# A change to a kernel

A Trainium2 kernel in raw Bass. Each change is traced through the code before it is run; then its result is given, and at the end why.

## The inputs

From the reference program:

~~~python
D_MODEL = 1024
BATCH = 1
SEQ = 256
DEPTH = 2
N_MIXERS = 2
N_CONV_LAYERS = (DEPTH + 1) // 2
N_ATTN_LAYERS = DEPTH // 2
N_HEADS = 16
HEAD_DIM = D_MODEL // N_HEADS
MOBA_BLOCK = 256
MOBA_TOP_K = 3
Q_CHUNK = 64
CONV_WIDTH = 31
D_FF = 4 * D_MODEL
N_MOD = 6
EPS = 1e-6
GRID_W = 64
CTX_LEN = 256
CHUNK = 128
A_WIDTH = 2 * D_MODEL
A_GROUPS = 8
A_GW = A_WIDTH // A_GROUPS
HEAD_DIM_2 = 64
N_HEADS_2 = D_MODEL // HEAD_DIM_2
N_KV_HEADS = N_HEADS_2 // 4
GQA_GROUP = N_HEADS_2 // N_KV_HEADS
B_WIDTH = N_HEADS_2 * HEAD_DIM_2
KV_WIDTH = N_KV_HEADS * HEAD_DIM_2
WINDOW = 128
ATT_BLOCK = 128
BAND = ATT_BLOCK + 2 * WINDOW
ROPE_AXIS_DIM = HEAD_DIM_2 // 2
ROPE_BASE = 10000.0
LN_EPS = 1e-5
NEG_INF = -1e30
_drawn_inputs = setup_inputs
def setup_inputs(seed=0):
    out = dict(first_inputs(seed))
    for name, value in second_inputs(seed + 1).items():
        if name != "x":
            out[name + "_2"] = value
    return out
def setup_inputs(seed=0):
    import zlib
    import numpy as np
    out = dict(_drawn_inputs(seed))
    spreads = {}
    factors = {'conv_b_in': 8.0,
     'conv_dw_b': 7.645,
     'conv_ln_b': 8.0,
     'conv_b_out': 8.0,
     'attn_q_norm_g': 8.0,
     'attn_k_norm_g': 6.382,
     'ctx_2': 8.0,
     'c_ctx_2': 4.108,
     'ada_b_2': 8.0,
     'ln_b_2': 4.027,
     'a_ln_g_2': 8.0,
     'a_ln_b_2': 8.0,
     'a_b_s_2': 8.0,
     'b_w_in_2': 2.703,
     'b_sink_2': 64.0,
     'b_w_out_2': 2.768}
    for name, (base, spread) in spreads.items():
        noise = np.random.default_rng([zlib.crc32(name.encode()), seed]).standard_normal(out[name].shape)
        drawn = base * np.exp(spread * noise) if base else spread * noise
        out[name] = __import__('jax').numpy.asarray(drawn.astype(out[name].dtype))
    for name, factor in factors.items():
        out[name] = (out[name] * factor).astype(out[name].dtype)
    return out
~~~

## The kernel

This version passes the check below. Parts that the changes do not touch are left out, as marked.

~~~python
import math
from contextlib import ExitStack
import numpy as np
import concourse.bass as bass
from concourse import mybir
P = 128
D = 1024
KT = D // P
T = 256
UC = 256
UNIT = KT * UC
RING = 4
SPLITS = 2
PAIRS = 3
HEADS = 16
DH = D // HEADS
TAPS = 31
PAD = TAPS - 1
ALPHA = math.sqrt(2.0)
EPS = 1e-6
LN_EPS = 1e-5
NEG = -1e30
SCALE = 1.0 / math.sqrt(DH)
# ... lines 24 to 27 left out
AX = mybir.AxisListType.X
# ... lines 29 to 31 left out
UNITS = []
# ... lines 33 to 38 left out
QKV = len(UNITS)
UNITS += [("q", j) for j in range(4)] + [("k", j) for j in range(4)] + [("v", j) for j in range(4)]
WO = len(UNITS)
# ... lines 42 to 102 left out
DRAINED = []
# ... lines 104 to 117 left out
SET = [KT * i for i in range(12)]
# ... lines 119 to 129 left out
for _name, _k in (
    ("ada_b", 96), ("ada_b_2", 48), ("mix_g", 16), ("mlp_g", 16),
    ("conv_b_in", 16), ("conv_dw", TAPS * 8), ("conv_dw_b", 8), ("conv_ln_g", 8), ("conv_ln_b", 8),
    ("conv_b_out", 8), ("qn_g", 1), ("kn_g", 1), ("ln_g_2", 16), ("ln_b_2", 16), ("a_ln_g", 16),
    ("a_ln_b", 16), ("sink", HEADS),
):
    COLS[_name] = _c
    _c += _k
NCOL = _c
CONV_PE = 4
CONV_EARLY = 6
DIAGS = 30
DIAG_GROUP = 10
# ... lines 143 to 149 stand in the diff
    _c += _k
NCONST = _c
RESIDENT = CONST["alibi"]
def f_index(w):
    return sum(1 for u in UNITS[:w] if u[0] == "w1")
def head_of(k, off):
    return 4 * (2 * (k // 4) + off) + k % 4
def build(nc, stream, cols_in, cond_in, const_in, x_in, ctx_in, ws_in, bs_in, out):
    with ExitStack() as ctx:
        def sb(name, shape, dt=F32):
            return ctx.enter_context(nc.sbuf_tensor(name, shape, dt))
        def sem(name):
            return ctx.enter_context(nc.semaphore(name))
# ... lines 163 to 165 left out
        X = sb("X", [P, KT, T])
        C = sb("C", [P, KT, T])
        XH = sb("XH", [P, KT, 2 * T], F32R)
        XL = sb("XL", [P, KT, 2 * T], F32R)
        FH = sb("FH", [P, 2 * KT * T], F32R)
        FL = sb("FL", [P, 2 * KT * T], F32R)
        V = sb("V", [P, 8192])
        HT = sb("HT", [P, KT * T])
        cond = sb("cond", [P, 2, D])
        dot = sb("dot", [P, 2, 2, KT])
        EV = sb("EV", [P, 2, 2 * T])
        WS = sb("WS", [P, 8, P])
        BS = sb("BS", [P, 8, P])
        SM = sb("SM", [P, 2, 2 * T])
        RR = sb("RR", [P, 2, P])
        col = sb("col", [P, NCOL])
# ... lines 182 to 188 stand in the diff
        shift3 = sb("shift3", [P, 2, KT])
        mod1 = sb("mod1", [P, 12, KT])
        mod2 = sb("mod2", [P, 6, 2, KT])
        gate_b = sb("gate_b", [P, KT])
        rows = sb("rows", [P, 3, T])
        bst = sb("bst", [P, 4, 8, 6])
        mv = sb("mv", [P, 4, 2])
        vr = sb("vr", [P, 4])
        sm = sb("sm", [P, 3, 12])
        prod = ctx.enter_context(nc.psum_tensor("prod", [P, PAIRS, 1024], F32))
        misc = ctx.enter_context(nc.psum_tensor("misc", [P, 2, 512], F32))
        def stat_rows(n):
            if n == 6:
                return GX[:, 0:T], GX[:, T:2 * T], GX[:, 2 * T:3 * T], misc[:, 1, :]
            return rows[:, 0, :], rows[:, 1, :], rows[:, 2, :], misc[:, 0, :]
# ... lines 204 to 215 stand in the diff
        def cl(name, i=0, n=1):
            return col[:, COLS[name] + i:COLS[name] + i + n]
        U = V[:, 0:KT * (T + PAD)].rearrange("p (k t) -> p k t", k=KT)
        CV = V[:, 2304:2304 + 2048].rearrange("p (k t) -> p k t", k=KT)
        TS = V[:, 4352:4352 + 2048].rearrange("p (k t) -> p k t", k=KT)
        DG = V[:, 4352:4352 + DIAGS * P].rearrange("p (n c) -> p n c", n=DIAGS)
        Q = V[:, 0:2048].rearrange("p (k t) -> p k t", k=KT)
        K1 = V[:, 2048:4096].rearrange("p (k t) -> p k t", k=KT)
        V1 = V[:, 4096:6144].rearrange("p (t c) -> p t c", t=2)
        VA = V[:, :].rearrange("p (t c) -> p t c", t=4)
# ... lines 226 to 231 left out
        ROPED = [(Q[:, 2 * j:2 * j + 2, :], Q_hi[:, 2 * j:2 * j + 2, :], Q_lo[:, 2 * j:2 * j + 2, :])
# ... lines 233 to 236 left out
        H = HT[:, :].rearrange("p (k t) -> p k t", k=KT)
        GU = [HT[:, 0:1024], GX[:, :]]
        TZ = HT[:, 1024:2048]
        RSB = EV[:, :, :].rearrange("p a (b c) -> p (a b) c", c=P)
        F_hi = FH[:, :].rearrange("p (b k t) -> p b k t", b=2, k=KT)
        F_lo = FL[:, :].rearrange("p (b k t) -> p b k t", b=2, k=KT)
        G_hi = FH[:, :].rearrange("p (k t) -> p k t", k=KT)
        G_lo = FL[:, :].rearrange("p (k t) -> p k t", k=KT)
# ... lines 245 to 252 stand in the diff
        params_loaded = sem("params_loaded")
        x_loaded = sem("x_loaded")
        ctx_loaded = sem("ctx_loaded")
        tables_loaded = sem("tables_loaded")
# ... lines 257 to 260 left out
        unit_done = sem("unit_done")
# ... lines 262 to 276 left out
        acts_hi = sem("acts_hi")
        acts_lo = sem("acts_lo")
        x_updated = sem("x_updated")
        drained = {"act": sem("drained_act"), "dve": sem("drained_dve"), "x": x_updated}
# ... lines 281 to 292 left out
        y_ready = sem("y_ready")
        f_hi = sem("f_hi")
        f_sq = sem("f_sq")
        f_lo = sem("f_lo")
# ... lines 297 to 315 stand in the diff
        v_stats = sem("v_stats")
        v_prep = sem("v_prep")
        v_rstd = sem("v_rstd")
        v_normed = sem("v_normed")
# ... lines 320 to 384 left out
        def _(act):
            A = nc.scalar.activation
# ... lines 387 to 419 left out
            def drain(w):
# ... lines 421 to 426 left out
                if kind == "conv_g":
                    j = u[1]
                    for i in range(2):
                        if j >= 1:
                            act.wait_ge(drained["dve"], DRAINED[w - 2][1])
                        A(EV[:, j % 2, i * T:(i + 1) * T], tiles(w, T)[:, i, :], ACT.Tanh,
                          bias=half_b[:, 2 * j + i:2 * j + i + 1], scale=0.5).then_inc(gate_tanh, 1)
                elif kind == "conv_out":
# ... lines 435 to 438 left out
                    for i in range(2):
# ... lines 440 to 442 left out
                        ins = A(e[:, i * T:(i + 1) * T], tiles(w, T)[:, i, :], ACT.Identity,
                                bias=gate_b[:, k:k + 1], scale=mod1[:, 2, k:k + 1])
# ... lines 445 to 455 left out
                elif kind in ("q", "k"):
                    j = u[1]
                    dst, sq = (Q, H) if kind == "q" else (K1, C)
# ... lines 459 to 477 left out
                elif kind == "a_z":
# ... lines 479 to 481 left out
                    A(TZ, pair(w), ACT.Tanh, scale=0.5).then_inc(g_act, 1)
# ... lines 483 to 485 left out
                    A(G_hi[:, 2 * (j % 4):2 * (j % 4) + 2, :], GU[j % 2].rearrange("p (i t) -> p i t", i=2),
                      ACT.Copy).then_inc(g_hi, 1)
                elif kind == "b_k":
                    A(K2[:, :, :], tiles(w, 2 * T), ACT.Copy).then_inc(drained["act"], 1)
                elif kind == "b_v":
                    A(V2[:, :, :], pair(w).rearrange("p (t c) -> p t c", t=4), ACT.Copy)\
                        .then_inc(drained["act"], 1)
                elif kind == "b_q":
                    j = u[1]
                    A(Q[:, 2 * j:2 * j + 2, :], tiles(w, T), ACT.Copy).then_inc(drained["act"], 1)
                elif kind == "b_z":
                    j = u[1]
                    if j >= 2:
                        act.wait_ge(drained["dve"], DRAINED[UNITS.index(("b_z", j - 2))][1])
                    A(EV[:, j % 2, :].rearrange("p (i t) -> p i t", i=2), tiles(w, T), ACT.Tanh, scale=0.5)\
                        .then_inc(z_tanh, 1)
                    if j >= 1:
                        roped_tiles_hi(j - 1, j if j < 3 else 4)
                n, j = LAST_UPDATE.get(w, (5, 0))
                if n in (2, 3, 4):
# ... lines 506 to 536 stand in the diff
                    act.wait_ge(roped, 3 * (n + 1))
                    A(hi, src, ACT.Copy).then_inc(roped_hi, 1)
            def attention_2():
                roped_tiles_hi(4, 5)
                for p in range(HEADS + 5):
                    if p < HEADS:
                        b = p % 3
                        for off in range(2):
                            act.wait_ge(pair_max, 2 * p + off + 1)
                            act.wait_ge(sink_set, 2 * p + off + 1)
                            A(S2[off][:, b, :], S2[off][:, b, :], ACT.Exp, bias=sm[:, b, off:off + 1],
                              scale=-1.0, accum_out=sm[:, b, 2 + off:3 + off]).then_inc(pair_exp, 1)
                    if 2 <= p < HEADS + 2:
                        h = p - 2
                        for off in range(2):
                            act.wait_ge(pair_turned, 2 * h + off + 1)
                            A(PT2[:, off, h % 2, :], prod[:, 2, 512 * off:512 * (off + 1)], ACT.Copy)\
                                .then_inc(pair_copied, 1)
                    if p >= 6 and p % 2 == 0:
                        k = (p - 6) // 2
                        act.wait_ge(o_gated, k + 1)
                        A(XH[:, k, 0:T], H[:, k, :], ACT.Copy).then_inc(acts_hi, 1)
# ... lines 559 to 611 left out
            for s in range(NW + 2):
# ... lines 613 to 627 left out
                if s in (MIX_B + 7, MIX_B + 8):
                    for k in range(4 * (s - (MIX_B + 7)), 4 * (s - (MIX_B + 6))):
                        act.wait_ge(x_restored, k + 1)
                        A(X[:, k, :], X[:, k, :], ACT.Identity, bias=half_b[:, 16 + k:17 + k],
                          scale=ALPHA).then_inc(x_scaled, 1)
# ... lines 633 to 639 left out
                if s == CTX_AT + 4:
                    act.wait_ge(acts_lo, SET[7])
                    A(C[:, :, :], C[:, :, :], ACT.Copy, scale=ALPHA).then_inc(x_scaled, 1)
# ... lines 643 to 649 left out
            squares(7, X, H, lambda k: act.wait_ge(centred, 24 + k + 1))
            rstd(7)
            for k in range(KT):
                act.wait_ge(h_scaled, 72 + k + 1)
                A(H[:, k, :], H[:, k, :], ACT.Identity, bias=cl("ln_b_2", 8 + k)).then_inc(h_final, 1)
        @block.gpsimd
        def _(pool):
            scale = nc.gpsimd.tensor_scalar
            def set_sink(p):
                for off in range(2):
                    h = head_of(p // 2, off)
                    scale(S2[off][:, p % 3, 512:513], cl("sink", h), -1.0, None, ALU.mult)\
# ... lines 662 to 667 stand in the diff
                set_sink(p)
            for p in range(HEADS):
                pool.wait_ge(pair_inverse, p + 1)
                m = S2[1][:, p % 3, 0:512]
                scale(m, m, sm[:, p % 3, 5:6], None, ALU.mult).then_inc(scaled_pool, 1)
# ... lines 673 to 675 left out
        def _(dve):
            vec = nc.vector
            stt, ts, tt = vec.scalar_tensor_tensor, vec.tensor_scalar, vec.tensor_tensor
            count = {"x": 0, "mod": 0, "dots": 0}
            def split_lo(w):
                n = WHERE[w]
                dve.wait_ge(weight_hi, w + 1)
                tt(w_lo[:, w % SPLITS, :, :].rearrange("p k c -> p (k c)"), raw[:, n % RING, :],
                   w_hi[:, w % SPLITS, :, :].rearrange("p k c -> p (k c)").bitcast(F32),
                   ALU.subtract).then_inc(unit_consumed, 1)
            def silu_cond(part, c, t):
                dve.wait_ge(cond_tanh, part)
                ts(t, t, 0.5, 0.5, ALU.mult, ALU.add).then_inc(cond_ready, 1)
                dve.wait_ge(cond_ready, 2 * part - 1)
                tt(c, t, c, ALU.mult).then_inc(cond_ready, 1)
                dve.wait_ge(cond_ready, 2 * part)
            def dots(n):
# ... lines 693 to 700 left out
                for i in range(2):
                    k = 2 * quarter + i
                    w = raw[:, n % RING, i * D:(i + 1) * D]
                    if block_no == 2:
# ... lines 705 to 707 left out
                        ins = vec.tensor_tensor_reduce(w, w, cond[:, 1, :], 1.0, 0.0, ALU.mult, ALU.add,
                                                       got[:, 1, k:k + 1])
                    else:
                        ins = vec.tensor_tensor_reduce(w, w, cond[:, 0, :], 1.0, 0.0, ALU.mult, ALU.add,
# ... lines 712 to 809 left out
            def drain(w):
# ... lines 811 to 887 left out
                elif kind == "b_z":
# ... lines 889 to 892 left out
                    ts(e, e, 0.5, 0.5, ALU.mult, ALU.add).then_inc(z_half, 1)
                    dve.wait_ge(z_half, j + 1)
                    tt(SZ[:, 2 * j:2 * j + 2, :], tiles(w, T), ei, ALU.mult)\
                        .then_inc(drained["dve"], 1)
# ... lines 897 to 901 left out
            def rope(bank, dst, index):
# ... lines 903 to 906 left out
                c2 = cos_t.unsqueeze(1).broadcast_to([P, 2, T])
                tt(r, misc[:, bank, :].rearrange("p (i t) -> p i t", i=2), s2, ALU.mult)\
                    .then_inc(roped, 1)
                tt(dst, dst, c2, ALU.mult).then_inc(roped, 1)
                dve.wait_ge(roped, 3 * index + 2)
                tt(dst, dst, r, ALU.add).then_inc(roped, 1)
                dve.wait_ge(roped, 3 * index + 3)
            def roped_tiles_lo(a, b):
                for n in range(a, b):
                    src, hi, lo = ROPED[n]
# ... lines 917 to 933 stand in the diff
                    dve.wait_ge(k_prep, 1)
                    vec.reciprocal(rk, rk).then_inc(k_prep, 1)
                if w in (QKV + 9, QKV + 10):
                    for b in range(2):
                        n = 2 * (w - (QKV + 9)) + b
                        dve.wait_ge(k_spread, n + 1)
                        dst = K1[:, 2 * n:2 * n + 2, :]
                        stt(out=dst, in0=dst, scalar=gqk[:, 0:1],
                            in1=misc[:, b, :].rearrange("p (i t) -> p i t", i=2), op0=ALU.mult,
                            op1=ALU.mult).then_inc(k_final, 1)
            def norm_values():
                dve.wait_ge(v_stats, 32)
                for t in range(4):
                    vec.bn_aggr(mv[:, t, :], bst[:, t, :, :]).then_inc(v_prep, 1)
                dve.wait_ge(v_prep, 4)
                ts(vr[:, :], mv[:, :, 1], LN_EPS, None, ALU.add).then_inc(v_prep, 1)
                dve.wait_ge(v_prep, 5)
                vec.reciprocal(vr[:, :], vr[:, :]).then_inc(v_prep, 1)
# ... lines 952 to 955 left out
            def mix_values(j):
                n = 7 * j
                for i in range(2):
                    stt(out=RR[:, i, :], in0=RSB[:, j, :], scalar=cl("a_ln_b", 2 * j + i),
                        in1=BS[:, j, :], op0=ALU.mult, op1=ALU.add).then_inc(g_dve, 1)
                dve.wait_ge(g_dve, n + 2)
                dve.wait_ge(mixed, j + 1)
                for i in range(2):
                    stt(out=SM[:, i, :].rearrange("p (c q) -> p c q", c=4),
# ... lines 965 to 967 left out
                        op0=ALU.mult, op1=ALU.add).then_inc(g_dve, 1)
                dve.wait_ge(g_dve, n + 4)
                w = UNITS.index(("a_u", j))
                dve.wait_ge(drained["act"], DRAINED[w][1])
                g = GU[j % 2]
                tt(g, g, SM[:, :, :].rearrange("p i t -> p (i t)"), ALU.mult).then_inc(g_dve, 1)
            def mix_gates(j, w):
# ... lines 975 to 977 left out
                ts(TZ, TZ, 0.5, 0.5, ALU.mult, ALU.add).then_inc(g_dve, 1)
                dve.wait_ge(g_dve, n + 6)
                tt(TZ, pair(w), TZ, ALU.mult).then_inc(drained["dve"], 1)
                dve.wait_ge(drained["dve"], DRAINED[w][1])
                tt(g, g, TZ, ALU.mult).then_inc(g_dve, 1)
                dve.wait_ge(g_dve, n + 7)
                dve.wait_ge(g_hi, j + 1)
                k = 2 * (j % 4)
                tt(G_lo[:, k:k + 2, :], g.rearrange("p (i t) -> p i t", i=2),
# ... lines 987 to 1027 stand in the diff
                    if p < HEADS:
                        k, t, b = p // 2, p % 2, p % 3
                        dve.wait_ge(pair_scored, p + 1)
                        if p >= 3:
                            dve.wait_ge(pair_turned, 2 * (p - 3) + 2)
                        for off in range(2):
                            h = head_of(k, off)
                            vec.tensor_tensor_reduce(
                                S2[off][:, b, 0:512], prod[:, p % 2, 512 * off:512 * (off + 1)],
                                window[:, t, :], -SCALE, neg_sink[:, h:h + 1], ALU.add, ALU.min,
                                sm[:, b, off:off + 1]).then_inc(pair_max, 1)
                    if 1 <= p <= HEADS:
                        e = (p - 1) % 3
                        dve.wait_ge(pair_exp, 2 * p)
                        vec.reciprocal(sm[:, e, 4:6], sm[:, e, 2:4]).then_inc(pair_inverse, 1)
                        dve.wait_ge(pair_inverse, p)
                        m = S2[0][:, e, 0:512]
                        ts(m, m, sm[:, e, 4:5], None, ALU.mult).then_inc(scaled_dve, 1)
                    if p == 0:
                        roped_tiles_lo(4, 5)
                    if p >= 5 and p % 2 == 1:
                        k = (p - 5) // 2
                        dve.wait_ge(pair_out, 2 * (k + 1))
                        tt(H[:, k, :], misc[:, k % 2, 0:T], SZ[:, k, :], ALU.mult).then_inc(o_gated, 1)
# ... lines 1052 to 1056 left out
            def boundary(n):
                if n in (0, MLP0, QKV, MLP1):
                    i, s, scale, shift = {0: (0, 0, 1, 0), MLP0: (2, 2, 4, 3), QKV: (3, 3, 7, 6),
# ... lines 1060 to 1157 left out
        def _(pe):
            mm = nc.tensor.matmul
            def sum_tiles(bank, c, src, ready, which=range(KT)):
                for k in which:
                    ready(k)
                    ins = mm(misc[:, bank, c:c + T], ones, src[:, k, :], start=(k == 0),
                             stop=(k == KT - 1), skip_group_check=True)
                if k == KT - 1:
                    ins.then_inc(stat_done, 1)
# ... lines 1167 to 1180 left out
            def three(out, lhs_hi, lhs_lo, rhs_hi, rhs_lo, start, stop):
                mm(out, lhs_hi, rhs_hi, start=start, stop=False)
                mm(out, lhs_hi, rhs_lo, start=False, stop=False)
                return mm(out, lhs_lo, rhs_hi, start=False, stop=stop)
            def unit(w):
                u = UNITS[w]
                kind = u[0]
                pe.wait_ge(unit_consumed, WHERE[w] + 1)
                if w >= PAIRS:
                    who, n = DRAINED[w - PAIRS]
# ... lines 1191 to 1198 stand in the diff
                    if s is not None:
                        pe.wait_ge(acts_lo, SET[s] + k + 1)
                if kind in ("v", "a_v", "b_v"):
                    nt = 2 if kind == "v" else 4
# ... lines 1203 to 1205 left out
                    for t, k in order:
                        if t == 0:
                            ready(k)
                        ins = three(pair(w)[:, t * UC:(t + 1) * UC],
                                    XH[:, k, t * P:(t + 1) * P], XL[:, k, t * P:(t + 1) * P],
                                    wh[:, k, :], wl[:, k, :], k == 0, k == KT - 1)
                else:
# ... lines 1213 to 1224 left out
                    for i, k in order:
# ... lines 1226 to 1228 left out
                            pe.wait_ge(g_lo, 4 * (u[1] + 1))
                        ins = three(tiles(w, nt)[:, i, :], wh[:, k, P * i:P * (i + 1)],
                                    wl[:, k, P * i:P * (i + 1)], hi[:, k, 0:nt], lo[:, k, 0:nt],
                                    k == 0, k == KT - 1)
# ... lines 1233 to 1251 stand in the diff
                    ins.then_inc(k_sum, 1)
                if w in (QKV + 9, QKV + 10):
                    pe.wait_ge(k_rstd, 1)
                    for b in range(2):
                        n = 2 * (w - (QKV + 9)) + b
                        if n >= 2:
                            pe.wait_ge(k_final, n - 1)
                        for i in range(2):
                            k = 2 * n + i
                            ins = mm(misc[:, b, T * i:T * (i + 1)], spread[:, P * k:P * (k + 1)], rk,
                                     start=True, stop=True)
                        ins.then_inc(k_spread, 1)
                if (kind == "a_u" and UNITS[w][1]) or UNITS[w] == ("a_z", 0):
# ... lines 1265 to 1268 left out
                    for i in range(2):
                        for t in range(4):
                            c = UC * j + P * i
                            ins = mm(misc[:, i, P * t:P * (t + 1)], VA[:, t, c:c + P], WS[:, j, :],
                                     start=True, stop=True)
                    ins.then_inc(mixed, 1)
                if kind == "b_z":
                    j = UNITS[w][1]
                    if j == 0:
                        pe.wait_ge(drained["act"], DRAINED[MIX_B + 3][1])
                    else:
                        pe.wait_ge(roped, 3 * (j - 1) + 1)
                    mm(misc[:, 0, :], perm, Q[:, 2 * j:2 * j + 2, :], start=True, stop=True)\
                        .then_inc(turned, 1)
                    if j == 2:
                        pe.wait_ge(drained["act"], DRAINED[UNITS.index(("b_k", 0))][1])
                        mm(misc[:, 1, :], perm, K2[:, :, 0:T], start=True, stop=True)\
# ... lines 1286 to 1327 stand in the diff
                    if p < HEADS:
                        k, t = p // 2, p % 2
                        if p == 1:
                            pe.wait_ge(drained["act"], DRAINED[B_OUT - 1][1])
                        if p >= 2:
# ... lines 1333 to 1335 left out
                        for term in range(3):
                            for off in range(2):
# ... lines 1338 to 1340 left out
                                ins = mm(prod[:, p % 2, 512 * off:512 * (off + 1)], q, key,
                                         start=(term == 0), stop=(term == 2))
                        ins.then_inc(pair_scored, 1)
                    if 2 <= p < HEADS + 2:
                        h = p - 2
                        for off in range(2):
                            pe.wait_ge(scaled_pool if off else scaled_dve, h + 1)
                            if h >= 1:
                                pe.wait_ge(pair_copied, 2 * (h - 1) + off + 1)
                            for c in range(4):
                                o = 512 * off + P * c
                                ins = nc.tensor.transpose(prod[:, 2, o:o + P],
                                                          S2[off][:, h % 3, P * c:P * (c + 1)], ident)
                            ins.then_inc(pair_turned, 1)
                    if p >= 3:
# ... lines 1356 to 1360 left out
                        for c in range(4):
                            for off in range(2):
                                g = 2 * (k // 4) + off
                                ins = mm(misc[64 * off:64 * off + DH, k % 2, P * t:P * (t + 1)],
# ... lines 1365 to 1368 left out
            def boundary(n):
# ... lines 1370 to 1372 left out
                elif n == CONV_OUT:
                    pe.wait_ge(drained["dve"], DRAINED[n - 1][1])
                    for i in range(NDIAG):
# ... lines 1376 to 1378 left out
                        ins = mm(conv_bank(k), DG[:, i % DIAGS, :], U[:, k, tap:tap + T],
# ... lines 1380 to 1390 left out
                elif n == MIX_A:
                    pe.wait_ge(params_loaded, 112)
                    for g in range(2):
                        ins = mm(misc[:, g, :], ones, WS[:, 4 * g:4 * (g + 1), :], start=True, stop=True)
# ... lines 1395 to 1417 left out
def _units(f):
# ... lines 1419 to 1421 left out
    rows = np.concatenate([np.arange(DH * h, DH * (h + 1)) for h in order])
# ... lines 1423 to 1425 left out
    A = 2 * D
    for u in UNITS:
        kind, j = u[0], u[-1]
# ... lines 1429 to 1479 left out
def _constants():
    t = np.zeros((P, NCONST), np.float32)
    p = np.arange(P)
    def put(name, a):
        t[:, CONST[name]:CONST[name] + a.shape[1]] = a
    put("ident", np.eye(P))
    put("ones", np.ones((P, P)))
    put("head_ones", (p[:, None] // DH == p[None, :] // DH).astype(np.float32))
    swap = np.zeros((P, P))
    swap[p ^ 16, p] = np.where(p & 16, 1.0, -1.0)
    put("perm", swap)
    by_head, spread = np.zeros((P, KT, HEADS)), np.zeros((P, KT, P))
    for k in range(KT):
        by_head[p, k, 2 * k + p // DH] = 1.0
# ... lines 1494 to 1500 stand in the diff
    far = [np.where(np.abs(k2 - (P * b + p[:, None])) <= 128, 0.0, NEG) for b in range(2)]
    put("window", np.concatenate([far[0], np.zeros((P, T)), far[1], np.zeros((P, T))], 1))
    n = 16
    inv = (10000.0 ** (-np.arange(n, dtype=np.float32) / n)).astype(np.float32)
    tok = np.arange(T)
    axis = np.where((p % 64)[:, None] < 32, (tok // 64)[None, :], (tok % 64)[None, :])
    ang = (axis.astype(np.float32) * inv[p % 16][:, None]).astype(np.float32)
    put("cos", np.cos(ang))
    put("sin", np.sin(ang))
# ... lines 1510 to 1534 left out
~~~

## The check

Each version is built for the chip and then run in the instruction-level simulator with its race detector on. The run must end, and the outputs must be finite and agree with the reference within bounds. A version can fail by a data race, a semaphore race, a deadlock, NaN or inf, wrong values, a read of memory that it has not written, or a refusal by the build. The simulator fills memory that was never written with NaN and refuses most reads of bytes that still belong to an earlier tile.

## Change 1, to the kernel above

~~~diff
--- before.py
+++ after.py
@@ -143,7 +143,7 @@
 NDIAG = TAPS * (KT - CONV_PE)
 CONST = {}
 _c = 0
-for _name, _k in (("ident", P), ("ones", P), ("head_ones", P), ("perm", P), ("slopes", HEADS),
+for _name, _k in (("ident", P), ("ones", P), ("head_ones", P), ("perm", P), ("slopes", 1),
                   ("alibi", 3 * P), ("by_head", KT * HEADS), ("spread", KT * P),
                   ("window", 4 * T), ("cos", T), ("sin", T)):
     CONST[_name] = _c
@@ -182,7 +182,6 @@
         con = sb("con", [P, RESIDENT])
         half_b = sb("half_b", [P, 24])
         GX = sb("GX", [P, 1024])
-        rq = sb("rq", [P, 2, HEADS])
         gqk = sb("gqk", [P, 1])
         neg_sink = sb("neg_sink", [P, HEADS])
         gain3 = sb("gain3", [P, 2, KT])
@@ -204,12 +203,13 @@
         ident = con[:, CONST["ident"]:CONST["ident"] + P]
         ones = con[:, CONST["ones"]:CONST["ones"] + P]
         head_ones = con[:, CONST["head_ones"]:CONST["head_ones"] + P]
-        slopes = con[:, CONST["slopes"]:CONST["slopes"] + HEADS]
+        slopes = con[0:HEADS, CONST["slopes"]:CONST["slopes"] + 1]
         perm = con[:, CONST["perm"]:CONST["perm"] + P]
         alibi = SM[:, 1, 0:3 * P]
         by_head = SM[:, 0, 0:KT * HEADS]
         spread = GX[0:HEADS, :]
         rk = SM[0:HEADS, 0, T:2 * T]
+        rq = rows[0:HEADS, 0, :]
         window = SM[:, :, :]
         cos_t = WS[:, 0:2, :].rearrange("p a b -> p (a b)")
         sin_t = WS[:, 2:4, :].rearrange("p a b -> p (a b)")
@@ -245,8 +245,8 @@
         cond_t = V[:, 2304:2304 + 2 * D].rearrange("p (i d) -> p i d", i=2)
         scrap = rows[:, 0:2, :].rearrange("p a t -> p (a t)").bitcast(mybir.dt.bfloat16)
         flat = C[:, :, :].rearrange("p k t -> p (k t)")
-        S1 = flat[:, 0:3 * 384].rearrange("p (b n) -> p b n", b=3)
-        PT1 = flat[:, 1152:1152 + 2 * 384].rearrange("p (b n) -> p b n", b=2)
+        S1 = [m[:, 0:3 * 384].rearrange("p (b n) -> p b n", b=3) for m in (flat, HT)]
+        PT1 = [m[:, 1152:1152 + 2 * 384].rearrange("p (b n) -> p b n", b=2) for m in (flat, HT)]
         S2 = [flat[:, 0:3 * 513].rearrange("p (b n) -> p b n", b=3),
               cond[:, :, :].rearrange("p b n -> p (b n)")[:, 0:3 * 513].rearrange("p (b n) -> p b n", b=3)]
         PT2 = V[:, 6144:8192].rearrange("p (o b n) -> p o b n", o=2, b=2)
@@ -297,19 +297,22 @@
         q_sum = sem("q_sum")
         q_prep = sem("q_prep")
         q_rstd = sem("q_rstd")
+        q_spread = sem("q_spread")
+        q_final = sem("q_final")
         k_sum = sem("k_sum")
         k_prep = sem("k_prep")
         k_rstd = sem("k_rstd")
         k_spread = sem("k_spread")
         k_final = sem("k_final")
-        scored = sem("scored")
-        z_ready = sem("z_ready")
-        max_ready = sem("max_ready")
-        exp_done = sem("exp_done")
-        p_ready = sem("p_ready")
-        p_turned = sem("p_turned")
-        pt_copied = sem("pt_copied")
-        head_out = sem("head_out")
+        alibi_scored = sem("alibi_scored")
+        alibi_max = sem("alibi_max")
+        alibi_exp = sem("alibi_exp")
+        alibi_inverse = sem("alibi_inverse")
+        alibi_scaled_dve = sem("alibi_scaled_dve")
+        alibi_scaled_pool = sem("alibi_scaled_pool")
+        alibi_turned = sem("alibi_turned")
+        alibi_copied = sem("alibi_copied")
+        alibi_out = sem("alibi_out")
         o_gated = sem("o_gated")
         row_sums = sem("row_sums")
         row_copied = sem("row_copied")
@@ -506,31 +509,35 @@
                     squares(n, X, H, lambda k: act.wait_ge(x_updated, LAST_XU[n] + k + 1),
                             (2 * j, 2 * j + 1))
                 if kind in ("k", "v"):
-                    if w == QKV + 5:
+                    if w == QKV + 4:
                         act.wait_ge(q_prep, 2)
-                        A(rq[:, :, :], rq[:, :, :], ACT.Sqrt).then_inc(q_rstd, 1)
+                        A(rq, rq, ACT.Sqrt).then_inc(q_rstd, 1)
                     if kind == "v" and u[1] == 0:
                         act.wait_ge(k_prep, 2)
                         A(rk, rk, ACT.Sqrt).then_inc(k_rstd, 1)
+                    if kind == "v" and u[1] == 3:
+                        nc.scalar.preload_act_table(ACT.Exp)
             def attention_1():
-                for i in range(HEADS + 5):
-                    if i < HEADS:
-                        slope = 2.0 ** (-8.0 * (i + 1) / HEADS)
-                        b = i % 3
-                        act.wait_ge(max_ready, 3 * (i + 1))
-                        for t, (a, c) in enumerate(((0, P), (P, 3 * P))):
-                            A(S1[:, b, a:c], S1[:, b, a:c], ACT.Exp, bias=sm[:, b, 2 + t:3 + t],
-                              scale=slope, accum_out=sm[:, b, 4 + t:5 + t]).then_inc(exp_done, 1)
-                    if 2 <= i < HEADS + 2:
-                        h = i - 2
-                        act.wait_ge(p_turned, h + 1)
-                        A(PT1[:, h % 2, :], prod[:, 1, 512 * (h % 2):512 * (h % 2) + 3 * P],
-                          ACT.Copy).then_inc(pt_copied, 1)
-                    if i >= 6 and i % 2 == 0:
-                        k = (i - 6) // 2
-                        act.wait_ge(head_out, 2 * (k + 1))
-                        A(XH[:, k, 0:T], prod[:, 2, 512 * (k % 2):512 * (k % 2) + T], ACT.Copy)\
-                            .then_inc(acts_hi, 1)
+                for p in range(KT + 5):
+                    if p < KT:
+                        b = p % 3
+                        for off in range(2):
+                            for t, (a, c) in enumerate(((0, P), (P, 3 * P))):
+                                i = 2 * off + t
+                                act.wait_ge(alibi_max, 4 * p + i + 1)
+                                A(S1[off][:, b, a:c], S1[off][:, b, a:c], ACT.Exp,
+                                  bias=sm[:, b, i:i + 1], scale=-1.0,
+                                  accum_out=sm[:, b, 4 + i:5 + i]).then_inc(alibi_exp, 1)
+                    if 2 <= p < KT + 2:
+                        h = p - 2
+                        for off in range(2):
+                            act.wait_ge(alibi_turned, 2 * h + off + 1)
+                            A(PT1[off][:, h % 2, :], prod[:, 2, 512 * off:512 * off + 3 * P], ACT.Copy)\
+                                .then_inc(alibi_copied, 1)
+                    if p >= 4 and p < KT + 4:
+                        k = p - 4
+                        act.wait_ge(alibi_out, k + 1)
+                        A(XH[:, k, 0:T], misc[:, k % 2, 0:T], ACT.Copy).then_inc(acts_hi, 1)
             def roped_tiles_hi(a, b):
                 for n in range(a, b):
                     src, hi, _ = ROPED[n]
@@ -662,6 +669,11 @@
                         .then_inc(sink_set, 1)
             pool.wait_ge(params_loaded, 32)
             scale(neg_sink[:, :], cl("sink", 0, HEADS), -1.0, None, ALU.mult).then_inc(sink_negated, 1)
+            for p in range(KT):
+                pool.wait_ge(alibi_inverse, p + 1)
+                for t, (a, c) in enumerate(((0, P), (P, 3 * P))):
+                    m = S1[1][:, p % 3, a:c]
+                    scale(m, m, sm[:, p % 3, 10 + t:11 + t], None, ALU.mult).then_inc(alibi_scaled_pool, 1)
             pool.wait_ge(acts_lo, SET[10])
             pool.wait_ge(mod_step, MOD_DONE[-1])
             for p in range(3):
@@ -917,17 +929,21 @@
                     dve.wait_ge(roped_hi, n + 1)
                     tt(lo, src, hi.bitcast(F32), ALU.subtract).then_inc(roped_lo, 1)
             def qk_norm(w):
+                if w == QKV + 4:
+                    dve.wait_ge(q_sum, 1)
+                    ts(rq, misc[0:HEADS, 0, 0:T], 1.0 / DH, EPS, ALU.mult, ALU.add).then_inc(q_prep, 1)
+                    dve.wait_ge(q_prep, 1)
+                    vec.reciprocal(rq, rq).then_inc(q_prep, 1)
                 if w == QKV + 5:
-                    dve.wait_ge(q_sum, 1)
-                    r = rq[:, :, :].rearrange("p t h -> p (t h)")
-                    ts(r, misc[:, 0, 0:2 * HEADS], 1.0 / DH, EPS, ALU.mult, ALU.add)\
-                        .then_inc(q_prep, 1)
-                    dve.wait_ge(q_prep, 1)
-                    vec.reciprocal(r, r).then_inc(q_prep, 1)
-                if w == QKV + 6:
                     dve.wait_ge(q_rstd, 1)
-                    for t in range(2):
-                        tt(rq[:, t, :], rq[:, t, :], slopes, ALU.mult).then_inc(q_prep, 1)
+                    ts(rq, rq, slopes, None, ALU.mult).then_inc(q_prep, 1)
+                if w in (QKV + 6, QKV + 7):
+                    for b in range(2):
+                        n = 2 * (w - (QKV + 6)) + b
+                        dve.wait_ge(q_spread, n + 1)
+                        dst = Q[:, 2 * n:2 * n + 2, :]
+                        tt(dst, dst, misc[:, b, :].rearrange("p (i t) -> p i t", i=2), ALU.mult)\
+                            .then_inc(q_final, 1)
                 if w == QKV + 8:
                     dve.wait_ge(k_sum, 1)
                     ts(rk, misc[0:HEADS, 0, 0:T], 1.0 / DH, EPS, ALU.mult, ALU.add).then_inc(k_prep, 1)
@@ -987,41 +1003,33 @@
                    G_hi[:, k:k + 2, :].bitcast(F32), ALU.subtract).then_inc(g_lo, 1)
             def attention_1():
                 dve.wait_ge(params_loaded, 112)
-                for i in range(HEADS + 6):
-                    if i < HEADS:
-                        slope = 2.0 ** (-8.0 * (i + 1) / HEADS)
-                        b = i % 3
-                        dve.wait_ge(scored, i + 1)
-                        if i >= 3:
-                            dve.wait_ge(p_turned, i - 2)
-                        o = 512 * (i % 2)
+                for p in range(KT + 6):
+                    if p < KT:
+                        b = p % 3
+                        dve.wait_ge(alibi_scored, p + 1)
+                        if p >= 3:
+                            dve.wait_ge(alibi_turned, 2 * (p - 3) + 2)
+                        for off in range(2):
+                            slope = 2.0 ** (-8.0 * (2 * p + off + 1) / HEADS)
+                            for t, (a, c) in enumerate(((0, P), (P, 3 * P))):
+                                i = 2 * off + t
+                                vec.tensor_tensor_reduce(
+                                    S1[off][:, b, a:c], prod[:, p % 2, 512 * off + a:512 * off + c],
+                                    alibi[:, a:c], -slope, 3.0e38, ALU.add, ALU.min,
+                                    sm[:, b, i:i + 1]).then_inc(alibi_max, 1)
+                    if 1 <= p <= KT:
+                        e = (p - 1) % 3
+                        dve.wait_ge(alibi_exp, 4 * p)
+                        vec.reciprocal(sm[:, e, 8:12], sm[:, e, 4:8]).then_inc(alibi_inverse, 1)
+                        dve.wait_ge(alibi_inverse, p)
                         for t, (a, c) in enumerate(((0, P), (P, 3 * P))):
-                            stt(out=S1[:, b, a:c], in0=prod[:, 0, o + a:o + c],
-                                scalar=rq[:, t, i:i + 1], in1=alibi[:, a:c], op0=ALU.mult,
-                                op1=ALU.add).then_inc(z_ready, 1)
-                    if 1 <= i <= HEADS:
-                        h = i - 1
-                        dve.wait_ge(exp_done, 2 * (h + 1))
-                        vec.reciprocal(sm[:, h % 3, 6:8], sm[:, h % 3, 4:6]).then_inc(p_ready, 1)
-                    if i < HEADS:
-                        dve.wait_ge(z_ready, 2 * (i + 1))
-                        vec.reduce_max(sm[:, b, 0:1], S1[:, b, 0:P], AX).then_inc(max_ready, 1)
-                        vec.reduce_max(sm[:, b, 1:2], S1[:, b, P:3 * P], AX).then_inc(max_ready, 1)
-                    for t, (a, c) in enumerate(((0, P), (P, 3 * P))):
-                        if 1 <= i <= HEADS:
-                            h = i - 1
-                            dve.wait_ge(p_ready, 3 * h + 1)
-                            ts(S1[:, h % 3, a:c], S1[:, h % 3, a:c], sm[:, h % 3, 6 + t:7 + t], None,
-                               ALU.mult).then_inc(p_ready, 1)
-                        if i < HEADS and t == 0:
-                            dve.wait_ge(max_ready, 3 * i + 2)
-                            ts(sm[:, b, 2:4], sm[:, b, 0:2], -slope, None, ALU.mult)\
-                                .then_inc(max_ready, 1)
-                    if i >= 7 and i % 2 == 1:
-                        k = (i - 7) // 2
+                            m = S1[0][:, e, a:c]
+                            ts(m, m, sm[:, e, 8 + t:9 + t], None, ALU.mult).then_inc(alibi_scaled_dve, 1)
+                    if p >= 5 and p < KT + 5:
+                        k = p - 5
                         dve.wait_ge(acts_hi, SET[4] + k + 1)
-                        tt(XL[:, k, 0:T], prod[:, 2, 512 * (k % 2):512 * (k % 2) + T],
-                           XH[:, k, 0:T].bitcast(F32), ALU.subtract).then_inc(acts_lo, 1)
+                        tt(XL[:, k, 0:T], misc[:, k % 2, 0:T], XH[:, k, 0:T].bitcast(F32),
+                           ALU.subtract).then_inc(acts_lo, 1)
             def attention_2():
                 dve.wait_ge(sink_negated, 1)
                 for p in range(HEADS + 5):
@@ -1191,8 +1199,6 @@
                     pe.wait_ge(drained[who], n)
                 wh, wl = w_hi[:, w % SPLITS], w_lo[:, w % SPLITS]
                 s = FIRST_OF_SET.get(w)
-                if w == WO:
-                    pe.wait_ge(acts_lo, SET[s + 1])
                 if kind == "b_k":
                     pe.wait_ge(acts_lo, SET[10])
                 def ready(k):
@@ -1233,19 +1239,28 @@
                 ins.then_inc(unit_done, 1)
             def after(w):
                 kind = UNITS[w][0]
-                if w == QKV + 5:
+                if w == QKV + 4:
+                    pe.wait_ge(params_loaded, 112)
                     pe.wait_ge(drained["act"], DRAINED[QKV + 3][1])
                     pe.wait_ge(acts_lo, SET[4])
-                    for t in range(2):
-                        for k in range(KT):
-                            c = HEADS * t + 2 * k
-                            ins = mm(misc[:, 0, c:c + 2], H[:, k, P * t:P * (t + 1)],
-                                     head_ones[:, 0:P:DH], start=True, stop=True)
+                    for k in range(KT):
+                        ins = mm(misc[0:HEADS, 0, 0:T], by_head[:, HEADS * k:HEADS * (k + 1)],
+                                 H[:, k, :], start=(k == 0), stop=(k == KT - 1))
                     ins.then_inc(q_sum, 1)
+                if w in (QKV + 6, QKV + 7):
+                    pe.wait_ge(q_prep, 3)
+                    for b in range(2):
+                        n = 2 * (w - (QKV + 6)) + b
+                        if n >= 2:
+                            pe.wait_ge(q_final, n - 1)
+                        for i in range(2):
+                            k = 2 * n + i
+                            ins = mm(misc[:, b, T * i:T * (i + 1)], spread[:, P * k:P * (k + 1)], rq,
+                                     start=True, stop=True)
+                        ins.then_inc(q_spread, 1)
                 if w == QKV + 8:
-                    pe.wait_ge(params_loaded, 112)
                     pe.wait_ge(drained["act"], DRAINED[QKV + 7][1])
-                    pe.wait_ge(q_prep, 1)
+                    pe.wait_ge(q_final, 4)
                     for k in range(KT):
                         ins = mm(misc[0:HEADS, 0, 0:T], by_head[:, HEADS * k:HEADS * (k + 1)],
                                  C[:, k, :], start=(k == 0), stop=(k == KT - 1))
@@ -1286,42 +1301,43 @@
                             .then_inc(turned, 1)
             def attention_1():
                 pe.wait_ge(k_final, 4)
-                pe.wait_ge(q_prep, 4)
-                pe.wait_ge(drained["act"], DRAINED[WO - 1][1])
-                for i in range(HEADS + 4):
-                    if i < HEADS:
-                        k, r = i // 2, 64 * (i % 2)
-                        if i >= 2:
-                            pe.wait_ge(z_ready, 2 * (i - 1))
-                        o = 512 * (i % 2)
-                        q = Q[r:r + DH, k, :]
-                        mm(prod[:, 0, o:o + P], q[:, 0:P], K1[r:r + DH, k, 0:P], start=True, stop=True)
-                        mm(prod[:, 0, o + P:o + 3 * P], q[:, P:2 * P], K1[r:r + DH, k, :],
-                           start=True, stop=True).then_inc(scored, 1)
-                    if i >= 4:
-                        h = i - 4
-                        k, r, b = h // 2, 64 * (h % 2), h % 2
-                        pe.wait_ge(pt_copied, h + 1)
-                        if k >= 2:
-                            pe.wait_ge(acts_lo, SET[4] + k - 1)
-                        o = 512 * (k % 2)
-                        v = V1[:, :, DH * h:DH * (h + 1)]
-                        mm(prod[r:r + DH, 2, o:o + P], v[:, 0, :], PT1[:, b, 0:P], start=True, stop=True)
-                        mm(prod[r:r + DH, 2, o + P:o + T], v[:, 0, :], PT1[:, b, P:2 * P],
-                           start=True, stop=False)
-                        mm(prod[r:r + DH, 2, o + P:o + T], v[:, 1, :], PT1[:, b, 2 * P:3 * P],
-                           start=False, stop=True).then_inc(head_out, 1)
-                    if 2 <= i < HEADS + 2:
-                        h = i - 2
-                        pe.wait_ge(p_ready, 3 * (h + 1))
+                for p in range(KT + 4):
+                    if p < KT:
+                        if p == 1:
+                            pe.wait_ge(drained["act"], DRAINED[WO - 1][1])
+                        if p >= 2:
+                            pe.wait_ge(alibi_max, 4 * (p - 2) + 4)
+                        for t, (a, c) in enumerate(((0, P), (P, 3 * P))):
+                            for off in range(2):
+                                r = 64 * off
+                                ins = mm(prod[:, p % 2, 512 * off + a:512 * off + c],
+                                         Q[r:r + DH, p, P * t:P * (t + 1)], K1[r:r + DH, p, 0:c - a],
+                                         start=True, stop=True)
+                        ins.then_inc(alibi_scored, 1)
+                    if 2 <= p < KT + 2:
+                        h = p - 2
+                        for off in range(2):
+                            pe.wait_ge(alibi_scaled_pool if off else alibi_scaled_dve, 2 * (h + 1))
+                            if h >= 1:
+                                pe.wait_ge(alibi_copied, 2 * (h - 1) + off + 1)
+                            for c in range(3):
+                                o = 512 * off + P * c
+                                ins = nc.tensor.transpose(prod[:, 2, o:o + P],
+                                                          S1[off][:, h % 3, P * c:P * (c + 1)], ident)
+                            ins.then_inc(alibi_turned, 1)
+                    if 3 <= p < KT + 3:
+                        h = p - 3
+                        pe.wait_ge(alibi_copied, 2 * (h + 1))
                         if h >= 2:
-                            pe.wait_ge(pt_copied, h - 1)
-                        turn(S1[:, h % 3, :], h % 2, 3)
-            def turn(src, b, n):
-                for c in range(n):
-                    ins = nc.tensor.transpose(prod[:, 1, 512 * b + P * c:512 * b + P * (c + 1)],
-                                              src[:, P * c:P * (c + 1)], ident)
-                ins.then_inc(p_turned, 1)
+                            pe.wait_ge(acts_lo, SET[4] + h - 1)
+                        for c, (t, a) in enumerate(((0, 0), (1, 0), (1, P))):
+                            for off in range(2):
+                                r = 64 * off
+                                v = V1[:, a // P, DH * (2 * h + off):DH * (2 * h + off + 1)]
+                                ins = mm(misc[r:r + DH, h % 2, P * t:P * (t + 1)], v,
+                                         PT1[off][:, h % 2, P * c:P * (c + 1)],
+                                         start=(c != 2), stop=(c != 1))
+                        ins.then_inc(alibi_out, 1)
             def attention_2():
                 pe.wait_ge(drained["dve"], DRAINED[B_OUT - 2][1])
                 for p in range(HEADS + 3):
@@ -1494,7 +1510,8 @@
         spread[2 * k + p // DH, k, p] = 1.0
     put("by_head", by_head.reshape(P, KT * HEADS))
     put("spread", spread.reshape(P, KT * P))
-    put("slopes", np.broadcast_to(SCALE * 2.0 ** (8.0 * np.arange(1, HEADS + 1) / HEADS), (P, HEADS)))
+    put("slopes", np.concatenate([SCALE * 2.0 ** (8.0 * np.arange(1, HEADS + 1) / HEADS),
+                                  np.zeros(P - HEADS)])[:, None])
     k1, k2 = np.arange(P)[None, :], np.arange(T)[None, :]
     d1, d2 = k1 - p[:, None], k2 - (P + p[:, None])
     put("alibi", np.concatenate([np.where(d1 <= 0, d1, NEG), np.where(d2 <= 0, d2, NEG)], 1))
~~~

### Trace

1. The hunks, in order.
- Table: `slopes` shrinks from 16 columns to 1, so RESIDENT = 4*128 + 1 = 513.
- The SBUF tensor `rq` goes. It becomes `rows[0:16, 0, :]`, and `slopes` becomes `con[0:16, one column]`.
- S1 and PT1 become two-entry lists, over `flat` (C) and over HT.
- Eight semaphores go. Nine `alibi_*` semaphores, `q_spread` and `q_final` arrive.
- ACT: Sqrt of rq moves to QKV+4, an Exp table preload is added, and attention_1 goes by pairs.
- Pool: scales S1[1].
- DVE: q statistics at QKV+4 and +5, Q scaled at QKV+6 and +7, attention_1 rewritten with `tensor_tensor_reduce`.
- PE: the WO wait on SET[5] goes, q_sum moves to QKV+4, q_spread is added, attention_1 is rewritten with its output in misc.
- `put("slopes")` becomes [128, 1].

2. Constants. `np.concatenate([16 values, zeros(112)])[:, None]` is [128, 1], matching `("slopes", 1)`. Partition h holds SCALE*2^(8(h+1)/16) for h = 0..15. `ts(rq, rq, slopes, ...)` takes [16, 256] and a [16, 1] SBUF scalar, both starting at partition 0. Offsets in `con` remain multiples of 4 bytes. SBUF use changes by about -188 bytes per partition.

3. q normalisation. After unit QKV+4, PE waits `params_loaded` 112, the act drain of QKV+3 and `acts_lo` 32. Eight matmuls with [128, 16] weights then write misc[0:16, 0, 0:256].
- DVE: `q_prep` 1 (affine), then 2 (reciprocal). ACT waits 2, takes Sqrt, and raises `q_rstd`. DVE at QKV+5 waits it and raises `q_prep` to 3. PE after QKV+6 waits 3.
- ACT's wait inside the QKV+4 step needs only PE's q_sum, which needs the QKV+3 drain. No cycle.
- Heads: by_head column 2k + p//64 sums head 2k or 2k+1, and spread row 2k + p//64 returns it to partition p. Correct.

4. misc turns for q. n = 0 and 1 write banks 0 and 1. n = 2 waits `q_final` 1 and n = 3 waits 2, the reads of the same banks. k_sum then waits `q_final` 4 before rewriting bank 0. Those waits also finish Q before any score. Bank 0's statistics read is closed by `q_prep` 3.

5. Does `rq` in `rows` meet another user? Norm 3 is finished once `acts_lo` reaches 32, which precedes q_sum and so the first rq write. Norm 4 starts after WO. `scrap` also covers rows[:, 0:2, :]. Its writer and that writer's place in the unit schedule are left out, so a clash between QKV+4 and QKV+7 cannot be shown. Likewise the gates of the constant DMAs are left out; the explicit wait for 112 precedes both by_head and spread, and `alibi` is behind DVE's wait.

6. Arithmetic. The score is q.k*rstd_q*SCALE/slope after gained K. The reduction stores -slope*(score + alibi) and its minimum from 3.0e38. This is minus the old logit. Exp with scale -1 and bias = minimum gives exp(logit - max). Masked entries are between about 3.9e27 and 7.1e29 before Exp, finite, and give 0. The diagonal key is always allowed, so no sum is zero.

7. sm columns: minima 0..3, sums 4..7, inverses 8..11, in a width of 12. DVE uses 8+t, Pool 10+t. Separate `wait_ge(alibi_inverse, p)` calls cover the reciprocal's same-engine read.

8. Reuse of slots. At DVE p = 3, slot 0 waits `alibi_turned` 2, so both transposes of pair 0 are complete. These waited `scaled_dve` 2 and `scaled_pool` 2, so Exp and Pool's reads of sm are over too. ACT rewrites sums only after the new `alibi_max`, behind DVE's older reciprocal. PT1 slot h%2 is rewritten after turned h at PE trip h+2; outputs of h-2 were issued at trip h+1, and the Trainium skill on TensorE states that matmuls complete in program order.

9. Is HT free for S1[1] and PT1[1]? H holds squares of q, whose PE read ended before `q_sum`. PT1 ends at 1152 + 768 = 1920 of 2048. Later squares into H follow WO's updates. C for S1[0] was read by k_sum, before `k_final`.

10. Trips for deadlock. PE p = 0..1 issues scores. At p = 2 it waits `alibi_max` 4, then `scaled` 2 (DVE p = 1, which needs score 2, already issued). At p = 3, output 0 waits `alibi_copied` 2, given by ACT p = 2. At p = 5, output 2 waits `acts_lo` 33; DVE p = 5 needs score 6 (issued earlier in PE p = 5), turned 6 (PE p = 4), exp 20 (ACT p = 4), and acts_hi 33 (ACT p = 4 after out 1). All available. Last, PE p = 10: output 7 waits 38 from DVE p = 10, whose acts_hi 38 comes from ACT p = 9. DVE finishes k = 7 at p = 12, inside range(14).

11. Output accumulation. The t=0 piece is start and stop. For t=1, key block 0 starts, block 1 has start False and stop True. The second start clears only has_written bits; the t=0 data remains, per the Trainium skill on PSUM. off = 0 and 1 use partitions 0-63 and 64-127, different quadrants and column tiles. Score row tiles 0 and 64 write different banks, so the row-tile warning is met.

12. The deleted WO wait. PE has waited for all 16 `alibi_copied` before outputs end, closing prod[:, 2]; `scaled` 16 implies every read of prod 0 and 1. `ready(k)` waits each XL tile. misc stays out of WO.

13. The first score writes prod[:, 0] after only `k_final` 4; the wait for the WO-1 drain now stands at p == 1. Which unit last used pair 0? If the omitted list has 8 conv input, 4 conv output and 32 MLP units, WO = 56 and WO-2 = 54 uses pair 0, while WO-1 uses pair 1. Then safety at p = 0 needs the QKV+10 drain ordered before `k_final` 4 or `unit_consumed`. Those go through DVE's split_lo and ACT's `weight_hi`; ACT's order of rounding and draining is left out. If it drains QKV+10 before rounding a unit that DVE splits before its QKV+10 step, the access is ordered; otherwise it would race. The printed lines decide neither.

14. Weighing: values, slot turns, misc banks and waits all close. The riskiest new access is the score into prod[:, 0] at p = 0, closed only as far as `pe.wait_ge(k_final, 4)` carries ACT's drain; `rows` against `scrap` is second. No printed line proves a fault, so the forecast is a pass, with a data race as the main alternative.

Verdict before the run: it passes the check (chance of passing: 66 in 100).

### Result

The version failed with a data race.

~~~text
PsumBankConflict: PSUM bank conflict (core 0): PE WRITE(prod) and the earlier Activation READ(prod) both use PSUM bank 0, partitions 0-31, and nothing orders them: the earlier instruction is Activation instruction #350 and engine PE is only synchronized with Activation instructions through #349.
Prior Instruction I-1163 : ACT Activation wait:S[unit_done]>=55 out=[dt.float32@V_set+4608:[[8192, 128], [1024, 2], [1, 256]]] in=[dt.float32@prod_set:[[3072, 128], [1, 512]], 0, 1, 0] func=ActivationFunctionType.Copy  update:S[drained_act]++1
Current Instruction I-7673 :  PE Matmult wait:S[k_final]>=4 out=[dt.float32@prod_set:[[3072, 128], [1, 128]]] in=[dt.float32@V_set+2048:[[8192, 64], [1, 128]], dt.float32@V_set:[[8192, 64], [1, 128]]] start_tensor_calc=True stop_tensor_calc=True tile_size=(64, 128) tile_position=(0, 0) 
~~~

## Why change 1 failed

Another version passed the same check. Against the failing version:

~~~diff
--- before.py
+++ after.py
@@ -1303,8 +1303,8 @@
                 pe.wait_ge(k_final, 4)
                 for p in range(KT + 4):
                     if p < KT:
-                        if p == 1:
-                            pe.wait_ge(drained["act"], DRAINED[WO - 1][1])
+                        if p < 2:
+                            pe.wait_ge(drained["act"], DRAINED[WO - 2 + p][1])
                         if p >= 2:
                             pe.wait_ge(alibi_max, 4 * (p - 2) + 4)
                         for t, (a, c) in enumerate(((0, P), (P, 3 * P))):
~~~

The message's ACT instruction waits `unit_done` >= 55, so it drains unit 54. Its output, V+4608, is `V1` at columns 512 to 767, which is `("v", 2)` = QKV+10 = WO-2. It reads 512 floats of `prod[:, 0]` bank 0. The PE matmul is the first score of p = 0, behind only `pe.wait_ge(k_final, 4)`.

That count comes from DVE after PE's `k_spread`. Neither waits for ACT to drain QKV+10. Issuing unit WO-1 waits only for the drain of WO-4. The old attention waited `DRAINED[WO - 1][1]` before its first score, and this cumulative ACT count covered WO-2. The change moved that wait to `if p == 1`, after p = 0 has written bank 0.

The repair waits `DRAINED[WO - 2 + p][1]` for p = 0 and 1: pair 0's drain, then pair 1's. It is a real edge, a cure.

The rule is in the message and in the Trainium skill's PSUM page: two engines on one bank and quadrant must be ordered. A chip run is exposed too, by a collision or by v values that the scores overwrite before ACT has read them. The intervening unit WO-1 makes the overlap unlikely in time, but nothing forbids it (not run).

The trace in hindsight. Step 13 found the place, the bank and the unit (WO = 56, WO-2 = 54), then closed with "The printed lines decide neither". It gave weight to an accidental path, `weight_hi` to `split_lo` to `unit_consumed`, and step 14 turned that into a pass.

The printed code argued the other way. The last three units before attention fill all three pairs, and unit WO-1 waits only for WO-4. So whichever of them holds pair 0, no printed PE wait names its drain before p = 0. `k_final` depends on the statistics in misc, not on the value drain. The model was `attention_2`, which waits `DRAINED[B_OUT - 2][1]` before its loop and `DRAINED[B_OUT - 1][1]` at p == 1. The change copied only the second wait.

The other counts recomputed (188 bytes, the `acts_lo` waits 33 and 38, the `alibi_*` turns) hold. Step 5's doubt about `rows` and `scrap` concerns lines that the passing version also has. It passed the check.

To carry over. When a drain wait moves from before a loop into a later trip, find for each PSUM pair the last unit that used it, and require a wait that covers that unit's drain (its own count or a later cumulative one of the same engine will do) before the trip that first rewrites it. A semaphore fed by another engine's separate chain does not stand in for that drain.
